# A change to a kernel

A Trainium2 kernel in raw Bass. Each change is traced through the code before it is run; then its result is given, and at the end why.

## The inputs

From the reference program:

~~~python
D_MODEL = 1024
BATCH = 1
SEQ = 512
DEPTH = 1
MLA_HEADS = 8
MLA_NOPE = 64
MLA_ROPE = 32
MLA_V = 64
MLA_QK = MLA_NOPE + MLA_ROPE
MLA_Q_RANK = 384
MLA_KV_RANK = 256
ROPE_THETA = 10000.0
NSA_HEADS = 8
NSA_KV_HEADS = 2
NSA_GROUP = NSA_HEADS // NSA_KV_HEADS
NSA_HEAD_DIM = 64
N_BRANCH = 3
CMP_BLOCK = 32
CMP_STRIDE = 16
CMP_HIDDEN = 128
SEL_BLOCK = 64
SEL_TOP_N = 16
WINDOW = 512
FORCE_SCORE = 1e4
REL_BUCKETS = 32
REL_MAX_DIST = 128
D_FF = 4 * D_MODEL
Q_BLOCK = 128
SEL_Q_BLOCK = 64
EPS = 1e-6
MLA_OUT = MLA_HEADS * MLA_V
NSA_OUT = NSA_HEADS * NSA_HEAD_DIM
MIX_WIDTH = MLA_OUT + NSA_OUT
IN_SPLIT_SIZES = (MLA_Q_RANK, MLA_KV_RANK, MLA_ROPE, NSA_HEADS * NSA_HEAD_DIM,
                  2 * N_BRANCH * NSA_KV_HEADS * NSA_HEAD_DIM, N_BRANCH * NSA_HEADS)
D_IN = sum(IN_SPLIT_SIZES)
kernel_name = "hymba_mla_nsa_hybrid_block"
_drawn_inputs = setup_inputs
def setup_inputs(seed: int = 0) -> dict:
    key = jax.random.key(seed)
    ks = jax.random.split(key, 21)
    L = DEPTH
    def nrm(k, shape, scale):
        return jax.random.normal(k, shape, jnp.float32) * scale
    def gain(k, shape):
        return 1.0 + 0.01 * jax.random.normal(k, shape, jnp.float32)
    return {
        "x": nrm(ks[0], (BATCH, SEQ, D_MODEL), 1.0),
        "ln1_g": gain(ks[1], (L, D_MODEL)),
        "w_in": nrm(ks[2], (L, D_MODEL, D_IN), D_MODEL ** -0.5),
        "mla_cq_norm_g": gain(ks[3], (L, MLA_Q_RANK)),
        "mla_ckv_norm_g": gain(ks[4], (L, MLA_KV_RANK)),
        "mla_w_uq": nrm(ks[5], (L, MLA_Q_RANK, MLA_HEADS * MLA_QK), MLA_Q_RANK ** -0.5),
        "mla_w_ukv": nrm(ks[6], (L, MLA_KV_RANK, MLA_HEADS * (MLA_NOPE + MLA_V)), MLA_KV_RANK ** -0.5),
        "mla_q_gain": gain(ks[7], (L, MLA_QK)),
        "mla_k_gain": gain(ks[8], (L, MLA_QK)),
        "nsa_q_gain": gain(ks[9], (L, NSA_HEAD_DIM)),
        "nsa_k_gain": gain(ks[10], (L, N_BRANCH, NSA_HEAD_DIM)),
        "nsa_cmp_pe": nrm(ks[11], (L, 2, CMP_BLOCK, NSA_HEAD_DIM), 0.1),
        "nsa_cmp_w1": nrm(ks[12], (L, 2, CMP_BLOCK * NSA_HEAD_DIM, CMP_HIDDEN), (CMP_BLOCK * NSA_HEAD_DIM) ** -0.5),
        "nsa_cmp_w2": nrm(ks[13], (L, 2, CMP_HIDDEN, NSA_HEAD_DIM), CMP_HIDDEN ** -0.5),
        "rel_bias": nrm(ks[14], (REL_BUCKETS, NSA_HEADS), 0.5),
        "grp_norm_mla": gain(ks[15], (L, MLA_OUT)),
        "grp_norm_nsa": gain(ks[16], (L, NSA_OUT)),
        "w_o": nrm(ks[17], (L, MIX_WIDTH, D_MODEL), MIX_WIDTH ** -0.5),
        "ln2_g": gain(ks[18], (L, D_MODEL)),
        "w_up": nrm(ks[19], (L, D_MODEL, D_FF), D_MODEL ** -0.5),
        "w_down": nrm(ks[20], (L, D_FF, D_MODEL), D_FF ** -0.5),
    }
def setup_inputs(seed=0):
    import zlib
    import numpy as np
    out = dict(_drawn_inputs(seed))
    spreads = {}
    factors = {'ln1_g': 4.749,
     'mla_cq_norm_g': 8.0,
     'mla_ckv_norm_g': 7.623,
     'mla_q_gain': 8.0,
     'mla_k_gain': 8.0,
     'nsa_q_gain': 8.0,
     'nsa_k_gain': 8.0,
     'grp_norm_mla': 8.0,
     'grp_norm_nsa': 8.0,
     'ln2_g': 7.643}
    for name, (base, spread) in spreads.items():
        noise = np.random.default_rng([zlib.crc32(name.encode()), seed]).standard_normal(out[name].shape)
        drawn = base * np.exp(spread * noise) if base else spread * noise
        out[name] = __import__('jax').numpy.asarray(drawn.astype(out[name].dtype))
    for name, factor in factors.items():
        out[name] = (out[name] * factor).astype(out[name].dtype)
    return out
~~~

## The kernel

This version passes the check below. Parts that the changes do not touch are left out, as marked.

~~~python
from contextlib import ExitStack
import concourse.bass as bass
import numpy as np
from concourse import mybir
F32 = mybir.dt.float32
F32R = mybir.dt.float32r
ALU = mybir.AluOpType
ACT = mybir.ActivationFunctionType
AX = mybir.AxisListType
P = 128
D_MODEL, SEQ, D_FF = 1024, 512, 4096
NT = SEQ // P
KD = D_MODEL // P
HEADS = 8
NOPE, ROPE, QK, VD = 64, 32, 96, 64
Q_RANK, KV_RANK = 384, 256
# ... lines 17 to 21 left out
EPS = 1e-6
# ... lines 23 to 33 left out
N_UP = D_FF // P
RAW, RING = 3, 5
STARTED = 4
PAIRS = (N_UP - STARTED) // 2
STEPS = N_UP // 4
# ... lines 39 to 50 left out
    def add(what, count, width, split=True, first=0):
        out.extend((what, i, width, split) for i in range(first, count))
# ... lines 53 to 75 left out
PIECES = weight_pieces()
PIECE_AT = {(what, i): n for n, (what, i, _, _) in enumerate(PIECES)}
X_AGAIN = PIECE_AT["w1", 3]
APART = PIECE_AT["up", 0]
SPLIT_AT = {n: m for m, n in enumerate(n for n, p in enumerate(PIECES) if p[3] and n != APART)}
SPLITS = list(SPLIT_AT)
N_WEIGHTS = PIECE_AT["P", 0]
G_AT = ["G3", "G4", "G1", "G7"]
COPIES = {}
SP_COPIES = list(range(9, 25))
# ... lines 86 to 92 stand in the diff
TAP = CMP_STRIDE + SEQ + CMP_STRIDE
NEAR = 640
# ... lines 95 to 101 left out
    def mark(self, key=0):
        self.count += self.step
        self.known[self.name, key] = self.count
        return self.sem, self.step
    def at(self, key=0):
        return self.sem, self.known.get((self.name, key), self.step)
UNITS = [("mla", t, h) for t in range(NT) for h in range(HEADS)]
# ... lines 109 to 150 left out
def last_user(piece):
    what, i, _, _ = PIECES[piece]
# ... lines 153 to 204 left out
for _kind, _ in OUTS:
# ... lines 206 to 219 left out
def build(nc, a, out, known):
    with ExitStack() as ctx:
        base = (nc.sbuf_base + 63) // 64 * 64
        top = [base]
        def place(name, cols, dt=F32, at=None, parts=P):
            off = top[0] if at is None else at
            if at is None:
                top[0] += cols * 4
            assert off + cols * 4 <= nc.sbuf_usable_end, (name, off)
            return nc.alloc_sbuf_tensor_at(name, [parts, cols], dt, offset=off)[:, :]
        def psum(name):
            return ctx.enter_context(nc.psum_tensor(name, [P, 512], F32))[:, :]
        def signal(name, step=1):
            return Signal(nc, ctx, name, known, step)
        x_pad = place("x", NT * (D_MODEL + 4)).rearrange("p (t d) -> p t d", t=NT)
        x, x_eps, x_square = x_pad[:, :, 0:D_MODEL], x_pad[:, :, D_MODEL:D_MODEL + 1], x_pad[:, :, 0:D_MODEL + 1]
        raw = place("raw", RAW * 1024).rearrange("p (s n) -> p s n", s=RAW)
        w_hi = place("w_hi", RING * 1024, F32R).rearrange("p (s n) -> p s n", s=RING)
        w_lo = place("w_lo", RING * 1024, F32R).rearrange("p (s n) -> p s n", s=RING)
        act_hi = place("act_hi", KD * SEQ, F32R).rearrange("p (k s) -> p k s", k=KD)
# ... lines 240 to 245 left out
        r_nk = top[0]
# ... lines 247 to 271 left out
        c_row = place("c_row", NT * (Q_RANK + KV_RANK), at=r_mla + 4096).rearrange("p (t n) -> p t n", t=NT)
# ... lines 273 to 277 left out
        c_lo = place("c_lo", 5 * SEQ, F32R, at=r_bias + 5 * SEQ * 4).rearrange("p (k s) -> p k s", k=5)
        x_later = place("x_t", (NT - 1) * D_MODEL, at=r_work).rearrange("p (t k s) -> p t k s", t=NT - 1, k=KD)
# ... lines 280 to 285 stand in the diff
        qk_out = place("qk_out", HEADS * QK, at=base + 6144)
        qk_sq = place("qk_sq", HEADS * QK, at=base + 9216)
# ... lines 288 to 323 left out
        g_tmp = [place(f"g_tmp{e}", 512, at=at).rearrange("p (k s) -> p k s", k=4)
# ... lines 325 to 327 left out
        def halves_of(n):
            if n == APART:
                return apart_hi, apart_lo
            m = SPLIT_AT[n] % RING
            return w_hi[:, m, :], w_lo[:, m, :]
        def quads(tile, width=4):
            return tile.rearrange("p (c n) -> p c n", c=width)
        def job_halves(d):
# ... lines 336 to 338 left out
            k, cols = ((0, 0), (4, 2 * P), (0, 2 * P))[d - RING]
# ... lines 340 to 350 left out
        def rows_factor(g):
            if g in G_AT:
                return g_all[:, G_AT.index(g), 0, :, :], g_all[:, G_AT.index(g), 1, :, :]
# ... lines 354 to 360 stand in the diff
            return n_q[:, :, (2 + half) * P:(3 + half) * P]
        def pair_slots(p):
# ... lines 363 to 386 left out
        ss_ln, rs_ln = stat(NT), stat(NT)
# ... lines 388 to 394 left out
        neg_rs, gain1 = stat(NT), stat(KD)
        banks = [psum(f"bank{i}") for i in range(8)]
# ... lines 397 to 403 stand in the diff
        consts_in, gainc_in, gain1_in = signal("consts_in", 16), signal("gainc_in", 16), signal("gain1_in", 16)
        onehot_in, vec_out = signal("onehot_in", 16), signal("vec_out", 16)
# ... lines 406 to 409 left out
        hi_done, lo_done = signal("hi_done"), signal("lo_done")
        piece_used, taps_used = signal("piece_used"), signal("taps_used")
        dense_done, turned = signal("dense_done"), signal("turned")
        scores, mixed = signal("scores"), signal("mixed")
        pair_hi, pair_lo = signal("pair_hi"), signal("pair_lo")
        squares, copied, turn_hi = signal("squares"), signal("copied"), signal("turn_hi")
# ... lines 416 to 418 left out
        summed, scaled, turn_lo = signal("summed"), signal("scaled"), signal("turn_lo")
        lows, dve_pt, o_used = signal("lows"), signal("dve_pt"), signal("o_used")
        mixed_last = signal("mixed_last")
        dve_step, x2_done, sq_done, factor_lo = signal("dve_step"), signal("x2_done"), signal("sq_done"), signal("factor_lo")
        part_in, factor_diff, job_used = signal("part_in"), signal("factor_diff"), signal("job_used")
        rows_kept, g_kept, g_sum, g_hi, g_lo, uv_done = signal("rows_kept"), signal("g_kept"), signal("g_sum"), signal("g_hi"), signal("g_lo"), signal("uv_done")
        weight_diff, pair_kept, pair_out, pair_relu = signal("weight_diff"), signal("pair_kept"), signal("pair_out"), signal("pair_relu")
        y_done = signal("y_done")
        rsqrt_done, pool_step, roped = signal("rsqrt_done"), signal("pool_step"), signal("roped")
        mix_done = signal("mix_done")
        vec_dram = nc.dram_tensor("bias_by_distance", [HEADS, VEC], F32, kind="Internal").ap()
        sums_dram = nc.dram_tensor("down_sums", [len(SUM_JOBS), P, 1024], F32, kind="Internal").ap()
# ... lines 431 to 436 left out
        def raw_free(n):
            what, i, _, split = PIECES[n]
# ... lines 439 to 447 left out
        def used_by(n):
            what, i, _, _ = PIECES[n]
# ... lines 450 to 472 left out
        def pair_banks(p):
            x_, z_ = (D, S)[p % 2]
            return x_, z_, T[p % 2][:, 0:2 * P]
        def latent_bank(t):
            return (S + O)[t]
# ... lines 478 to 500 left out
        def copy_quadrants(engine, kind, k):
            if kind == "up":
                engine.dma_start(up_sums[k], a["w_pairs"][k // 2, 0]).then_inc(*up_copied[k // BATCH].mark(k))
# ... lines 504 to 521 stand in the diff
                    sp.wait_ge(*raw_free(n - RAW))
                if what == "quad" and n + 1 - RAW >= PIECE_AT["quad", (0, 0)]:
                    j = PIECES[n - RAW]
                    if j[0] == "quad":
                        sp.wait_ge(*dve_step.at(("w_diff", j[1][1])))
                if what == "sum" and PIECES[n - RAW][0] == "quad":
                    sp.wait_ge(*dve_step.at(("w_diff", PIECES[n - RAW][1][1])))
                if what == "sum":
                    k = SUM_JOBS.index(i)
                    sp.wait_ge(*sum_added[k % 4].at(k))
                    source = sums_dram[k]
                elif what in ("A", "B"):
                    k = 2 * i + int(what == "B")
                    sp.wait_ge(*up_added[k // BATCH].at(BATCH * (k // BATCH) + BATCH - 1))
# ... lines 536 to 542 stand in the diff
                if n == X_AGAIN:
                    sp.wait_ge(*turned.at(("orow", "mla", NT - 1)))
                    for t in range(2):
                        sp.dma_start(x[:, t, :], a["x"][t * P:(t + 1) * P, :]).then_inc(*x_back.mark(t))
                if n == PIECE_AT["wo", 5]:
                    sp.wait_ge(*mixed.at(LAST_OF[OUTS.index(("win", 3))]))
                    for t in range(2, NT):
                        sp.dma_start(x[:, t, :], a["x"][t * P:(t + 1) * P, :]).then_inc(*x_rest.mark(t))
                if n == 4:
                    sp.dma_start(gain_c, a["gain_c"]).then_inc(*gainc_in.mark())
                if n == 6:
                    sp.dma_start(consts[:, P:CONST_LOADED], a["consts"][:, P:]).then_inc(*consts_in.mark())
# ... lines 555 to 563 left out
            sp.wait_ge(*y_out.at(Y_ORDER[-1]))
        @block.gpsimd
        def _(pool):
            pool.memset(half_neg, -0.5).then_inc(*pool_step.mark("half"))
            pool.memset(x_eps, (D_MODEL * EPS) ** 0.5).then_inc(*pool_step.mark("eps"))
# ... lines 569 to 571 left out
            def rsqrt(key, out_, in_, width, after=None):
                pool.tensor_scalar(in_, in_, 1.0 / width, EPS, ALU.mult, ALU.add).then_inc(*pool_step.mark(("ms", key)))
                pool.wait_ge(*pool_step.at(("ms", key)))
                n = in_.shape[1]
# ... lines 576 to 582 stand in the diff
            pool.dma_start(onehot, a["onehot"]).then_inc(*onehot_in.mark("table"))
            def latent_rsqrt(b, t):
                c, width = (t, Q_RANK) if b == "cq" else (NT + t, KV_RANK)
                pool.wait_ge(*squares.at((b, t)))
# ... lines 587 to 590 left out
            pool.tensor_scalar(const("g_q"), const("g_q"), -float(QK) ** -0.5, 1.0, ALU.mult, ALU.mult).then_inc(*pool_step.mark("gq"))
            pool.tensor_scalar(const("g_nq"), const("g_nq"), -float(HD) ** -0.5, 1.0, ALU.mult, ALU.mult).then_inc(*pool_step.mark("gnq"))
# ... lines 593 to 699 left out
                pool.tensor_tensor(rs_ln[:, t:t + 1], ss_ln[:, t:t + 1], half_neg[:, 0:1], ALU.pow).then_inc(*rsqrt_done.mark(("ln2", t)))
# ... lines 701 to 712 left out
            for p in range(PAIRS):
                pool.wait_ge(*dense_done.at(("A", p)))
                add_half(2 * p)
                pool.wait_ge(*dense_done.at(("B", p)))
                add_half(2 * p + 1)
            for h in range(2 * PAIRS, 2 * len(SUM_JOBS)):
                pool.wait_ge(*job_free(1 + (h - 2 * PAIRS) * 5 // 4))
# ... lines 720 to 731 stand in the diff
                    act.wait_ge(*used_by(SPLITS[SPLIT_AT[n] - RING]))
                if PIECES[n][0] == "wo":
                    act.wait_ge(*consts_in.at())
                    for j, gain in enumerate(group_gains(n)):
                        ins = act.activation(hi[:, 512 * j:512 * j + 512], raw[:, n % RAW, 512 * j:512 * j + 512], ACT.Copy, scale=gain)
                elif PIECES[n][0] in IN_BLOCKS:
                    if n == 0:
# ... lines 739 to 744 stand in the diff
                else:
                    ins = act.activation(hi[:, 0:width], raw[:, n % RAW, 0:width], ACT.Copy)
                ins.then_inc(*hi_done.mark(n))
            def after(group):
                for n in SPLIT_AFTER.get(group, ()):
                    split_hi(n)
            def to_hi(key, dst, cols, width):
# ... lines 752 to 755 left out
                act.activation(dst, src, ACT.Copy).then_inc(*turn_hi.mark(key))
            def ln1_square(t):
                act.wait_ge(*x_in[t].at())
# ... lines 759 to 795 stand in the diff
                act.wait_ge(*dense_done.at(key))
                act.wait_ge(*squares.at(("ckv", t - 1) if t else ("cq", NT - 1)))
                act.activation(square[:, KV_RANK:KV_RANK + ROPE], bank[:, KV_RANK:KV_RANK + ROPE], ACT.Square, scale=rs, accum_out=ss_kr[:, t:t + 1]).then_inc(*squares.mark(("kr", t)))
                act.activation(square[:, 0:KV_RANK], bank[:, 0:KV_RANK], ACT.Square, scale=rs, accum_out=ss_c[:, NT + t:NT + t + 1]).then_inc(*squares.mark(key))
                act.activation(kr[:, t, :], bank[:, KV_RANK:KV_RANK + ROPE], ACT.Copy, scale=rs).then_inc(*copied.mark(("kr", t)))
                act.activation(c_row[:, t, Q_RANK:], bank[:, 0:KV_RANK], ACT.Copy, scale=rs).then_inc(*copied.mark(key))
# ... lines 802 to 812 stand in the diff
            split_hi(SPLITS[10])
            latent_hi("cq", 2)
# ... lines 815 to 911 left out
            def pair_his(n):
                if n in PAIR_KEYS:
                    t = PAIR_KEYS[n]
                    cols = slice(t * P, (t + 1) * P)
# ... lines 916 to 959 left out
            def ln_his(t, halves=range(2)):
                for half in halves:
                    to_hi(("ln2", t, half), act_hi[:, 4 * half:4 * half + 4, t * P:(t + 1) * P], 4, P)
# ... lines 963 to 1010 left out
            def factor_hi_of(g, a):
                act.wait_ge(*g_sum.at((g, a)))
                if g == "G6":
                    act.wait_ge(*dense_done.at(("up", STARTED - 1)))
                act.activation(rows_factor(g)[0][:, :, a * P:(a + 1) * P], g_part(g, a), ACT.Copy).then_inc(*g_hi.mark((g, a)))
# ... lines 1016 to 1025 left out
            def keep(p):
                if p >= 2:
                    act.wait_ge(*pair_out.at(("diagonal", p - 2)))
                act.wait_ge(*dense_done.at(("A", p)))
                act.activation(pair_sum(p), pair_banks(p)[1].rearrange("p (h s) -> p h s", h=2), ACT.Copy).then_inc(*pair_kept.mark(p))
# ... lines 1031 to 1033 left out
            def diagonal_square(p):
                act.wait_ge(*pair_out.at(("diagonal", p)))
                squared(("diagonal", p), diagonal(p), -1.0)
# ... lines 1037 to 1051 stand in the diff
                act.wait_ge(*dense_done.at(key))
                act.activation(a_all[:, f, :], up_bank(f), ACT.Relu).then_inc(*relu_done.mark(f))
                act.wait_ge(*relu_done.at(f))
# ... lines 1055 to 1098 left out
        def _(dve):
            def split_lo(n):
                width, (hi, lo) = PIECES[n][2], halves_of(n)
                dve.wait_ge(*hi_done.at((n, 0) if PIECES[n][0] in IN_BLOCKS else n))
                if PIECES[n][0] == "wo":
                    for j, gain in enumerate(group_gains(n)):
                        cols = slice(512 * j, 512 * j + 512)
                        ins = dve.scalar_tensor_tensor(lo[:, cols], raw[:, n % RAW, cols], gain,
                                                       hi[:, cols].bitcast(F32), ALU.mult, ALU.subtract)
                elif PIECES[n][0] in IN_BLOCKS:
# ... lines 1109 to 1114 stand in the diff
                else:
                    ins = dve.tensor_tensor(lo[:, 0:width], raw[:, n % RAW, 0:width],
                                            hi[:, 0:width].bitcast(F32), ALU.subtract)
                ins.then_inc(*lo_done.mark(n))
            def after(group):
                for n in SPLIT_AFTER.get(group, ()):
                    split_lo(n)
            def to_lo(key, dst, hi, cols):
                dve.wait_ge(*turn_hi.at(key))
                src = TD[bank_of("T", key)][:, 0:cols * P].rearrange("p (k s) -> p k s", k=cols)
# ... lines 1125 to 1135 stand in the diff
                    dve.wait_ge(*turned.at(("ln2", t + 2, 1)))
                ins = dve.scalar_tensor_tensor(ln2_row[:, t % 2, cols], x[:, t, cols], rs_ln[:, t:t + 1], gain_ln2[:, cols], ALU.mult, ALU.mult)
                if cols.stop == D_MODEL:
                    ins.then_inc(*scaled.mark(("ln2", t)))
            def ln_lows(t, name, halves=range(2)):
                for half in halves:
                    if name == "ln2" and t >= 2:
                        dve.wait_ge(*rows_kept.at((t, half)))
                    to_lo((name, t, half), act_lo[:, 4 * half:4 * half + 4, t * P:(t + 1) * P],
                          act_hi[:, 4 * half:4 * half + 4, t * P:(t + 1) * P], 4)
# ... lines 1146 to 1160 stand in the diff
                dve.tensor_copy(bias_vec[:, lo:hi], TD[bank_of("T", ("vec", j))][32 * j:32 * j + 8, 0:hi - lo]).then_inc(*dve_step.mark(f"vec{j}"))
# ... lines 1162 to 1179 stand in the diff
            latent_lo("cq", 1)
            for j in range(4):
# ... lines 1182 to 1189 left out
            def head_sums(name, t):
                n = QK if name == "uq" else NOPE
                dve.wait_ge(*squares.at((name, t, 1)))
# ... lines 1193 to 1357 left out
            def pair_los(n):
                if n - 1 in PAIR_KEYS:
                    t = PAIR_KEYS[n - 1]
                    cols = slice(t * P, (t + 1) * P)
# ... lines 1362 to 1368 left out
                if n - 1 in PAIR_QUERIES:
                    t = PAIR_QUERIES[n - 1]
                    dst = q_pairs[t % 2]
                    cols = slice(t * P, (t + 1) * P)
# ... lines 1373 to 1516 left out
            dve.wait_ge(*rsqrt_done.at(("mix", 1, 0)))
            dve.wait_ge(*turned.at(("mix", 1, 2)))
            dve.tensor_scalar(mix_row[:, 1, :], o_nsa[:, 0, :], rs_mix[:, NT:NT + 1], None, ALU.mult).then_inc(*mixed_last.mark())
            def factor_sum(g, a):
# ... lines 1521 to 1528 stand in the diff
                    ins = dve.tensor_tensor(dst, late(0), late(1), ALU.subtract)
                elif g == "G4":
                    dve.tensor_copy(dst, early(0)).then_inc(*g_kept.mark(a))
                    dve.wait_ge(*g_kept.at(a))
                    ins = dve.tensor_tensor(dst, early(1), dst, ALU.subtract)
                elif g == "G6":
                    ins = dve.scalar_tensor_tensor(dst, early(0), -1.0, late(0), ALU.mult, ALU.subtract)
                else:
                    ins = dve.scalar_tensor_tensor(dst, early(1), -1.0, late(1), ALU.mult, ALU.subtract)
                ins.then_inc(*g_sum.mark((g, a)))
            def factor_low(g, a):
                hi, lo = (h[:, :, a * P:(a + 1) * P] for h in rows_factor(g))
                dve.wait_ge(*g_hi.at((g, a)))
                dve.tensor_tensor(lo, g_part(g, a), hi.bitcast(F32), ALU.subtract).then_inc(*g_lo.mark((g, a)))
# ... lines 1543 to 1554 left out
            def cross_out(p):
                x_, _, _ = pair_banks(p)
                dve.wait_ge(*pair_kept.at(p))
                dve.tensor_tensor(cross(p), halves(x_)[:, ::-1, :], pair_sum(p), ALU.add).then_inc(*pair_out.mark(("cross", p)))
            def first_out(p):
                w_ = pair_banks(p)[2]
                z = pair_sum(p)
                dve.wait_ge(*dense_done.at(("D", p)))
# ... lines 1563 to 1565 left out
            def diagonal_out(p):
                x_, _, _ = pair_banks(p)
                dve.wait_ge(*dense_done.at(("B", p)))
                dve.wait_ge(*pair_out.at(("first", p)))
                dve.tensor_tensor(diagonal(p), halves(x_), pair_sum(p), ALU.add).then_inc(*pair_out.mark(("diagonal", p)))
            def row_diffs(i):
# ... lines 1572 to 1601 stand in the diff
            after(("up", 2))
            diff_lo(1)
            after(("up", 3))
            def weight_difference(i):
                for q in (0, 3):
                    n = PIECE_AT["quad", (q, i)]
                    dve.wait_ge(*raw_in[n % RAW].at(n))
                if i:
                    dve.wait_ge(*lo_done.at(("m1", i - 1)))
                else:
                    dve.wait_ge(*dense_done.at(("D", PAIRS - 2)))
                n = PIECE_AT["quad", (0, i)]
                dve.tensor_tensor(w_diff, quads(raw[:, n % RAW, :]), quads(raw[:, (n + 1) % RAW, :]), ALU.subtract).then_inc(*dve_step.mark(("w_diff", i)))
# ... lines 1615 to 1721 left out
        def _(pe):
# ... lines 1723 to 1737 left out
            def piece(what, i):
                n = PIECE_AT[what, i]
                pe.wait_ge(*lo_done.at(n))
                return halves_of(n)
# ... lines 1742 to 1774 left out
            def expand(name, t, c):
# ... lines 1776 to 1785 left out
                ins.then_inc(*dense_done.mark(key))
            def turn_heads(name, t):
                pe.wait_ge(*roped.at((name, t)))
                for half in range(2):
                    turn((name, t, half), [qk_out[:, (4 * half + h) * QK:(4 * half + h + 1) * QK] for h in range(4)],
                         (copied, ("turned", (name, t, half))))
# ... lines 1792 to 1803 stand in the diff
                    ins.then_inc(*dense_done.mark((name, t)))
                elif t == NT - 1:
# ... lines 1806 to 1818 left out
            for n in (512, 512, 256):
                pe.matmul(latent_bank(NT - 1)[:, 0:n], warm[:, 0:P], warm[:, 0:n], start=True, stop=True)
# ... lines 1821 to 1828 stand in the diff
                for t in range(NT):
                    latent_part("ckv", i, t)
# ... lines 1831 to 1836 left out
            def query_part(i, t):
                if i == 0:
                    pe.wait_ge(*copied.at(("ckv", t)))
# ... lines 1840 to 1921 left out
            def mix_pair(n):
                kind, t, _ = UNITS[n]
# ... lines 1924 to 1992 left out
            def project_out(g, t, c, j):
                key = ("wo", g, t, c)
                if j == 0:
                    take("D", key, (x2_done, (g, t, c)))
                    pe.wait_ge(*turn_lo.at(("mix", g, t)))
# ... lines 1998 to 2003 left out
                                (h[:, k * 512:(k + 1) * 512], l[:, k * 512:(k + 1) * 512]), j == 0 and k == 0, j == 1 and k == 1)
                if j:
# ... lines 2006 to 2011 stand in the diff
                for k in ks:
                    ws = slice(k * P, (k + 1) * P)
                    pe.matmul(dst, h[:, ws], act_hi[:, k, cols], start=k == 0, stop=False)
                    pe.matmul(dst, h[:, ws], act_lo[:, k, cols], start=False, stop=False)
                    ins = pe.matmul(dst, l[:, ws], act_hi[:, k, cols], start=False, stop=k == KD - 1)
                return ins
            last = len(UNITS)
            for n in range(last + 10):
# ... lines 2020 to 2048 left out
                    project_out(*job)
                for t in (3, 2):
                    if n - N_MLA == LN2_AT[t][2]:
# ... lines 2052 to 2074 stand in the diff
                for k in range(KD // 2):
                    pe.matmul(dst, h[:, k * P:(k + 1) * P], g_h[:, k, :], start=start and k == 0, stop=False, skip_group_check=onto)
                    pe.matmul(dst, h[:, k * P:(k + 1) * P], g_l[:, k, :], start=False, stop=False, skip_group_check=onto)
                    ins = pe.matmul(dst, l[:, k * P:(k + 1) * P], g_h[:, k, :], start=False, stop=k == KD // 2 - 1, skip_group_check=onto)
# ... lines 2079 to 2101 stand in the diff
                    pe.wait_ge(*g_sum.at(("G6", 0)))
                pe.wait_ge(*lo_done.at(("d", p)))
                pair_product(w_, d_halves[p % 2], "G1").then_inc(*dense_done.mark(("D", p)))
            def last_products(p):
                x_ = pair_banks(p)[0]
                if p == 0:
                    pe.wait_ge(*g_lo.at(("G7", 0)))
                    pe.wait_ge(*g_lo.at(("G6", 0)))
# ... lines 2110 to 2112 left out
                pair_product(x_[:, 0:2 * P], (h[:, 512:1024], l[:, 512:1024]), "G7", start=False, onto=True).then_inc(*dense_done.mark(("B", p)))
            def job(d):
# ... lines 2115 to 2120 left out
                closes, onto = i == STEPS - 1, m in ("m6", "m7")
                for t in range(2):
# ... lines 2123 to 2150 left out
                                    (h[:, ws, :], l[:, ws, :]), opens and j == 0, closes and j == 1, onto)
                    if i == STEPS - 1:
# ... lines 2153 to 2159 stand in the diff
                    own_products(p + 1)
                else:
# ... lines 2162 to 2174 left out
    half = ROPE // 2
# ... lines 2176 to 2184 left out
    return np.eye(P, dtype=np.float32), mask, rope.reshape(P, -1), onehot
def kernel(**inputs):
# ... lines 2187 to 2192 left out
    weights = np.zeros((N_WEIGHTS, P, 1024), np.float32)
    for n, (what, i, width, _) in enumerate(PIECES[:N_WEIGHTS]):
        if what in IN_BLOCKS:
            block = np.concatenate([w_in[:, lo:lo + m] for lo, m in IN_BLOCKS[what]], axis=1)
            part = chunks(block[2 * i * P:2 * (i + 1) * P])
        elif what in ("uq", "ukv"):
            part = v["mla_w_" + what][0][i * P:(i + 1) * P]
        elif what == "w1":
            part = chunks(v["nsa_cmp_w1"][0, i // 2, 8 * P * (i % 2):8 * P * (i % 2 + 1)])
        elif what == "wo":
            k, c = 4 * (i // 4) + 2 * (i % 2), i // 2 % 2
            part = chunks(w_o[k * P:(k + 2) * P, 512 * c:512 * (c + 1)])
        else:
            part = chunks(w_up[:, i * P:(i + 1) * P])
        weights[n, :, 0:width] = part.reshape(P, width)
    up = w_up.reshape(2, KD // 2, P, N_UP, P).transpose(3, 2, 0, 1, 4)[STARTED:].reshape(PAIRS, 2, P, 2, 512)
# ... lines 2209 to 2219 left out
    x_t = v["x"][0].reshape(NT, P, KD, P).transpose(0, 3, 2, 1).reshape(NT, P, D_MODEL)
# ... lines 2221 to 2227 left out
    for _ in range(2):
        nc = bacc.Bacc("TRN2", target_bir_lowering=False, num_devices=1)
        ins = {k: nc.dram_tensor(k, x.shape, mybir.dt.from_np(x.dtype), kind="ExternalInput").ap() for k, x in arrays.items()}
# ... lines 2231 to 2234 left out
~~~

## The check

Each version is built for the chip and then run in the instruction-level simulator with its race detector on. The run must end, and the outputs must be finite and agree with the reference within bounds. A version can fail by a data race, a semaphore race, a deadlock, NaN or inf, wrong values, a read of memory that it has not written, or a refusal by the build. The simulator fills memory that was never written with NaN and refuses most reads of bytes that still belong to an earlier tile.

## Change 1, to the kernel above

~~~diff
--- before.py
+++ after.py
@@ -86,7 +86,8 @@
 COPIES_ALL = [("up", k) for k in range(2 * PAIRS)] + [("down", k) for k in range(len(SUM_JOBS))]
 for _n, _copy in zip(SP_COPIES, COPIES_ALL):
     COPIES.setdefault(_n, []).append(_copy)
-TURNED_AT = {0: [(0, 0)], 2: [(1, 0), (2, 0), (3, 0)], 3: [(0, 1)], 4: [(1, 1), (2, 1), (3, 1)]}
+X_PARTS = {t: [(0, 2), (2, 4), (4, 8)] if t == 0 else [(0, 4), (4, 8)] for t in range(NT)}
+TURNED_AT = {0: [(0, 0)], 1: [(0, 1)], 2: [(1, 0), (2, 0), (3, 0)], 3: [(0, 2)], 4: [(1, 1), (2, 1), (3, 1)]}
 ROWS_AT = {4: (0, 1), 5: (2, 3)}
 UNIT_COPIES = {2 * _i: _copy for _i, _copy in enumerate(COPIES_ALL[len(SP_COPIES):])}
 Y_ORDER = [(0, 1), (1, 1), (2, 0), (3, 0), (2, 1), (3, 1), (0, 0), (1, 0)]
@@ -280,6 +281,7 @@
         x_first = place("x_first", D_MODEL, at=r_mk + 24576).rearrange("p (k s) -> p k s", k=KD)
         x_t = [x_first] + [x_later[:, t, :, :] for t in range(NT - 1)]
         ln_sq = place("ln_sq", D_MODEL + 1, at=r_mk + 16384)
+        ln_sq_v = place("ln_sq_v", D_MODEL, at=r_nk)
         ln2_row = place("ln2_row", 2 * D_MODEL, at=r_mk).rearrange("p (b n) -> p b n", b=2)
         ln2_sq = place("ln2_sq", D_MODEL + 1, at=r_mk + 8192)
         qk_row = place("qk_row", 2 * HEADS * QK, at=base).rearrange("p (b n) -> p b n", b=2)
@@ -354,7 +356,7 @@
             k, cols = {"B11": (0, 0), "B22": (4, 2 * P), "G6": (0, 2 * P)}[g]
             return act_hi[:, k:k + 4, cols:cols + 2 * P], act_lo[:, k:k + 4, cols:cols + 2 * P]
         def g_part(g, a):
-            return g_tmp[{"G1": 0, "G4": 1, "G7": 2, "G3": 3, "G6": 5 - a}[g]]
+            return g_tmp[{"G1": 0, "G4": 1, "G7": 2, "G3": 5 - 2 * a, "G6": 5 - a}[g]]
         def kept_rows(t, half):
             if t == NT - 1:
                 return bias[:, 0:4, half * P:(half + 1) * P]
@@ -397,7 +399,8 @@
         D, T, S, O = banks[0:2], banks[2:4], banks[4:6], banks[6:8]
         TD = T + D
         x_in = [signal(f"x_in{t}", 16) for t in range(NT)]
-        xt_in = [[signal(f"xt_in{t}{half}", 16) for half in range(2)] for t in range(NT)]
+        xt_in = [[signal(f"xt_in{t}{part}", 16) for part in range(len(X_PARTS[t]))] for t in range(NT)]
+        first_half_in = signal("first_half_in", 16)
         x_back, x_rest = signal("x_back", 16), signal("x_rest", 16)
         raw_in = [signal(f"raw_in{s}", 16) for s in range(RAW)]
         ident_in = signal("ident_in", 16)
@@ -504,18 +507,17 @@
             else:
                 m, step = SUM_JOBS[k]
                 engine.dma_start(sums_dram[k], a["w_down"][SUMS[m][0], step]).then_inc(*sum_copied[k // 8].mark(k))
-        first_piece_in = raw_in[0].mark(0)
         block = ctx.enter_context(nc.Block())
         @block.sync
         def _(sp):
             def load_x(t):
                 sp.dma_start(x[:, t, :], a["x"][t * P:(t + 1) * P, :]).then_inc(*x_in[t].mark())
-            def load_turned(t, half):
-                ks = slice(4 * half, 4 * half + 4)
-                sp.dma_start(x_t[t][:, ks, :], a["x_t"][t].rearrange("p (k s) -> p k s", k=KD)[:, ks, :]).then_inc(*xt_in[t][half].mark())
+            def load_turned(t, part):
+                ks = slice(*X_PARTS[t][part])
+                sp.dma_start(x_t[t][:, ks, :], a["x_t"][t].rearrange("p (k s) -> p k s", k=KD)[:, ks, :]).then_inc(*xt_in[t][part].mark())
             for n, (what, i, width, split) in enumerate(PIECES):
-                for t, half in TURNED_AT.get(n, ()):
-                    load_turned(t, half)
+                for t, part in TURNED_AT.get(n, ()):
+                    load_turned(t, part)
                 for t in ROWS_AT.get(n, ()):
                     load_x(t)
                 if n >= RAW:
@@ -536,7 +538,11 @@
                     source = up_sums[k]
                 else:
                     source = a["w_pairs"][i, 0] if what == "P" else a["w_down"][i[0], i[1]] if what == "quad" else a["weights"][n, :, 0:width]
-                if n:
+                if n == 0:
+                    half = width // 2
+                    sp.dma_start(raw[:, 0, 0:half], source[:, 0:half]).then_inc(*first_half_in.mark())
+                    sp.dma_start(raw[:, 0, half:width], source[:, half:width]).then_inc(*raw_in[0].mark(0))
+                else:
                     sp.dma_start(raw[:, n % RAW, 0:width], source).then_inc(*raw_in[n % RAW].mark(n))
                 for copy in COPIES.get(n, ()):
                     copy_quadrants(sp, *copy)
@@ -576,7 +582,7 @@
                 pool.tensor_tensor(out_, in_, half_neg[0:in_.shape[0], 0:n], ALU.pow).then_inc(*rsqrt_done.mark(key))
             pool.wait_ge(*pool_step.at("half"))
             for t in range(NT):
-                pool.wait_ge(*squares.at(("ln1", t)))
+                pool.wait_ge(*(dve_step if t % 2 else squares).at(("ln1", t)))
                 pool.tensor_tensor(rs_ln[:, t:t + 1], ss_ln[:, t:t + 1], half_neg[:, 0:1], ALU.pow).then_inc(*rsqrt_done.mark(("ln1", t)))
             pool.wait_ge(*rsqrt_done.at(("ln1", NT - 1)))
             pool.tensor_scalar(neg_rs, rs_ln, -1.0, 1.0, ALU.mult, ALU.mult).then_inc(*pool_step.mark("neg"))
@@ -720,12 +726,14 @@
                 add_half(h)
         @block.scalar
         def _(act):
-            act.dma_start(raw[:, 0, 0:PIECES[0][2]], a["weights"][0, :, 0:PIECES[0][2]]).then_inc(*first_piece_in)
             act.dma_start(gain1, a["ln1_g"]).then_inc(*gain1_in.mark())
             act.dma_start(ident, a["consts"][:, 0:P]).then_inc(*ident_in.mark())
             def split_hi(n):
                 width, hi = PIECES[n][2], halves_of(n)[0]
-                act.wait_ge(*raw_in[n % RAW].at(n))
+                if n == 0:
+                    act.wait_ge(*first_half_in.at())
+                else:
+                    act.wait_ge(*raw_in[n % RAW].at(n))
                 if n == APART:
                     act.wait_ge(*mix_done.at((0, NT - 1)))
                 elif SPLIT_AT[n] >= RING:
@@ -739,6 +747,8 @@
                         act.wait_ge(*gain1_in.at())
                     for j, gain in enumerate(norm_gains(n)):
                         cols = slice(j * width // 2, (j + 1) * width // 2)
+                        if n == 0 and j:
+                            act.wait_ge(*raw_in[0].at(0))
                         ins = act.activation(hi[:, cols], raw[:, n % RAW, cols], ACT.Copy, scale=gain)
                         if j == 0:
                             ins.then_inc(*hi_done.mark((n, 0)))
@@ -759,37 +769,34 @@
                 if t == 0:
                     act.wait_ge(*pool_step.at("eps"))
                 if t:
-                    act.wait_ge(*squares.at(("ln1", t - 1)))
+                    act.wait_ge(*squares.at(("ln1", 0)))
                 act.activation(ln_sq, x_square[:, t, :], ACT.Square, scale=D_MODEL ** -0.5, accum_out=ss_ln[:, t:t + 1]).then_inc(*squares.mark(("ln1", t)))
-            def ln1_hi(t, half):
-                act.wait_ge(*xt_in[t][half].at())
-                act.activation(act_hi[:, 4 * half:4 * half + 4, t * P:(t + 1) * P], x_t[t][:, 4 * half:4 * half + 4, :],
-                               ACT.Copy).then_inc(*turn_hi.mark(("ln1", t, half)))
+            def ln1_hi(t, part):
+                ks = slice(*X_PARTS[t][part])
+                act.wait_ge(*xt_in[t][part].at())
+                act.activation(act_hi[:, ks, t * P:(t + 1) * P], x_t[t][:, ks, :], ACT.Copy).then_inc(*turn_hi.mark(("ln1", t, part)))
             act.wait_ge(*pool_step.at("half"))
             act.activation(neg_rs, half_neg[:, 0:NT], ACT.Copy)
             ln1_hi(0, 0)
             split_hi(SPLITS[0])
+            ln1_hi(0, 1)
             split_hi(SPLITS[1])
             for t in range(1, NT):
                 ln1_hi(t, 0)
             split_hi(SPLITS[2])
-            ln1_hi(0, 1)
+            ln1_hi(0, 2)
             split_hi(SPLITS[3])
             for t in range(1, NT):
                 ln1_hi(t, 1)
             ln1_square(0)
-            ln1_square(1)
             split_hi(SPLITS[4])
-            ln1_square(2)
-            ln1_square(3)
-            def cq_out(t):
+            def cq_square(t):
                 key = ("cq", t)
                 act.wait_ge(*dense_done.at(key))
                 if t:
                     act.wait_ge(*squares.at(("cq", t - 1)))
                 act.wait_ge(*rsqrt_done.at(("ln1", t)))
                 act.activation(square[:, 0:Q_RANK], latent_bank(t)[:, 0:Q_RANK], ACT.Square, scale=rs_ln[:, t:t + 1], accum_out=ss_c[:, t:t + 1]).then_inc(*squares.mark(key))
-                act.activation(c_row[:, t, 0:Q_RANK], latent_bank(t)[:, 0:Q_RANK], ACT.Copy, scale=rs_ln[:, t:t + 1]).then_inc(*copied.mark(key))
             def ckv_out(t):
                 key = ("ckv", t)
                 bank, rs = latent_bank(t), rs_ln[:, t:t + 1]
@@ -802,11 +809,14 @@
             def latent_hi(name, t):
                 lo, n = (0, 3) if name == "cq" else (3, 2)
                 to_hi((name, t), c_hi[:, lo:lo + n, t * P:(t + 1) * P], n, P)
-            for m in (5, 6, 7):
+            cq_square(0)
+            ln1_square(2)
+            cq_square(1)
+            split_hi(SPLITS[5])
+            cq_square(2)
+            cq_square(3)
+            for m in (6, 7, 8):
                 split_hi(SPLITS[m])
-            for t in range(NT):
-                cq_out(t)
-            split_hi(SPLITS[8])
             split_hi(SPLITS[9])
             latent_hi("cq", 0)
             latent_hi("cq", 1)
@@ -1037,15 +1047,18 @@
             ln_his(1, [0])
             to_hi(("mix", 1, 0), act_hi[:, 4:8, 0:P], 4, P)
             ln_his(1, [1])
-            for g in ("G1", "G4", "G7"):
+            for g in ("G3", "G1", "G4"):
                 factor_hi_of(g, 1)
-            after(("wo", 1, 0, 0))
+            split_hi(PIECE_AT["up", 2])
+            factor_hi_of("G7", 1)
+            split_hi(PIECE_AT["up", 3])
             ln_square(0)
-            after(("wo", 1, 0, 1))
+            split_hi(PIECE_AT["P", 0])
+            factor_hi_of("G3", 0)
+            split_hi(PIECE_AT["A", 0])
+            ln_his(0)
             diff_hi(0)
-            ln_his(0)
-            factor_hi_of("G3", 1)
-            for g in ("G4", "G1", "G7", "G3"):
+            for g in ("G4", "G1", "G7"):
                 factor_hi_of(g, 0)
             for f in range(STARTED):
                 key = ("up", f)
@@ -1109,6 +1122,7 @@
                     for j, gain in enumerate(norm_gains(n)):
                         cols = slice(j * width // 2, (j + 1) * width // 2)
                         if j:
+                            ins.then_inc(*lo_done.mark((n, 0)))
                             dve.wait_ge(*hi_done.at(n))
                         ins = dve.scalar_tensor_tensor(lo[:, cols], raw[:, n % RAW, cols], gain,
                                                        hi[:, cols].bitcast(F32), ALU.mult, ALU.subtract)
@@ -1125,11 +1139,22 @@
                 if key[0] == "mix":
                     src = backwards(src)
                 dve.tensor_tensor(dst, src, hi.bitcast(F32), ALU.subtract).then_inc(*turn_lo.mark(key))
-            def ln1_low(t, half):
-                ks, cols = slice(4 * half, 4 * half + 4), slice(t * P, (t + 1) * P)
-                dve.wait_ge(*turn_hi.at(("ln1", t, half)))
+            def ln1_low(t, part):
+                ks, cols = slice(*X_PARTS[t][part]), slice(t * P, (t + 1) * P)
+                dve.wait_ge(*turn_hi.at(("ln1", t, part)))
                 dve.tensor_tensor(act_lo[:, ks, cols], x_t[t][:, ks, :], act_hi[:, ks, cols].bitcast(F32),
-                                  ALU.subtract).then_inc(*turn_lo.mark(("ln1", t, half)))
+                                  ALU.subtract).then_inc(*turn_lo.mark(("ln1", t, part)))
+            def row_square(t):
+                dve.wait_ge(*x_in[t].at())
+                if t == 3:
+                    dve.wait_ge(*dve_step.at(("ln1", 1)))
+                dve.tensor_tensor_reduce(ln_sq_v, x[:, t, :], x[:, t, :], 1.0 / D_MODEL, EPS, ALU.mult, ALU.add,
+                                         ss_ln[:, t:t + 1]).then_inc(*dve_step.mark(("ln1", t)))
+            def cq_copy(t):
+                dve.wait_ge(*squares.at(("cq", t)))
+                dve.wait_ge(*rsqrt_done.at(("ln1", t)))
+                dve.tensor_scalar(c_row[:, t, 0:Q_RANK], latent_bank(t)[:, 0:Q_RANK], rs_ln[:, t:t + 1], None,
+                                  ALU.mult).then_inc(*dve_step.mark(("cq_row", t)))
             def ln2_rows(t, cols=slice(0, D_MODEL)):
                 dve.wait_ge(*rsqrt_done.at(("ln2", t)))
                 if t + 2 < NT:
@@ -1146,15 +1171,23 @@
             dve.memset(warm, 1.0).then_inc(*dve_step.mark("warm"))
             ln1_low(0, 0)
             split_lo(SPLITS[0])
+            ln1_low(0, 1)
             split_lo(SPLITS[1])
             for t in range(1, NT):
                 ln1_low(t, 0)
             split_lo(SPLITS[2])
-            ln1_low(0, 1)
+            ln1_low(0, 2)
             split_lo(SPLITS[3])
             for t in range(1, NT):
                 ln1_low(t, 1)
+            row_square(1)
+            cq_copy(0)
             split_lo(SPLITS[4])
+            row_square(3)
+            cq_copy(1)
+            split_lo(SPLITS[5])
+            cq_copy(2)
+            cq_copy(3)
             def vec_out_of(j):
                 lo, hi = 512 * j, min(512 * (j + 1), VEC)
                 dve.wait_ge(*turned.at("vec"))
@@ -1162,18 +1195,20 @@
             def latent_row(name, t):
                 lo, hi, c = (0, Q_RANK, t) if name == "cq" else (Q_RANK, Q_RANK + KV_RANK, NT + t)
                 dve.wait_ge(*rsqrt_done.at((name, t)))
-                dve.wait_ge(*copied.at((name, t)))
+                dve.wait_ge(*(dve_step.at(("cq_row", t)) if name == "cq" else copied.at((name, t))))
                 dve.scalar_tensor_tensor(c_row[:, t, lo:hi], c_row[:, t, lo:hi], rs_c[:, c:c + 1], gain_c[:, lo:hi],
                                          ALU.mult, ALU.mult).then_inc(*scaled.mark((name, t)))
             def latent_lo(name, t):
                 lo, n = (0, 3) if name == "cq" else (3, 2)
                 at = (slice(None), slice(lo, lo + n), slice(t * P, (t + 1) * P))
                 to_lo((name, t), c_lo[at], c_hi[at], n)
-            for m in (5, 6, 7):
-                split_lo(SPLITS[m])
             dve.wait_ge(*gainc_in.at())
-            for t in range(NT):
-                latent_row("cq", t)
+            latent_row("cq", 0)
+            latent_row("cq", 1)
+            split_lo(SPLITS[6])
+            latent_row("cq", 2)
+            latent_row("cq", 3)
+            split_lo(SPLITS[7])
             split_lo(SPLITS[8])
             split_lo(SPLITS[9])
             latent_lo("cq", 0)
@@ -1521,8 +1556,10 @@
                 late = lambda half: kept_rows(a + 2, half)
                 early = lambda half: TD[bank_of("T", ("ln2", a, half))].rearrange("p (k s) -> p k s", k=4)
                 dst = g_part(g, a)
-                if a == 0 and g != "G6":
+                if a == 0 and g in ("G1", "G4", "G7"):
                     dve.wait_ge(*g_lo.at((g, 1)))
+                if (g, a) == ("G6", 0):
+                    dve.wait_ge(*g_lo.at(("G3", 0)))
                 if g == "G1":
                     ins = dve.tensor_tensor(dst, early(0), late(1), ALU.add)
                 elif g == "G3":
@@ -1572,30 +1609,31 @@
                 dve.wait_ge(*sq_done.at(("diagonal", 2 * i - 1) if i else STARTED - 1))
                 dve.tensor_tensor(quadrant((0, 1), i), quadrant((0, 0), i), quadrant((0, 1), i), ALU.subtract)
                 dve.tensor_tensor(quadrant((1, 0), i), quadrant((1, 0), i), quadrant((1, 1), i), ALU.subtract).then_inc(*uv_done.mark(i))
+            factor_sum("G3", 1)
             ln_lows(1, "ln2", [0])
             mix_lows(1, 0)
             ln_lows(1, "ln2", [1])
             for g in ("G1", "G4", "G7", "G6"):
                 factor_sum(g, 1)
+            split_lo(PIECE_AT["up", 2])
             residual(1, 0, 0)
-            after(("wo", 1, 0, 0))
             residual(1, 0, 1)
+            split_lo(PIECE_AT["up", 3])
+            factor_low("G3", 1)
+            factor_sum("G3", 0)
             ln2_rows(0)
-            after(("wo", 1, 0, 1))
+            split_lo(PIECE_AT["P", 0])
+            factor_low("G3", 0)
+            split_lo(PIECE_AT["A", 0])
+            ln_lows(0, "ln2")
+            for g in ("G4", "G1", "G7"):
+                factor_low(g, 1)
             diff_of(0)
             for g in ("G4", "G1", "G7"):
-                factor_low(g, 1)
+                factor_sum(g, 0)
             diff_lo(0)
-            ln_lows(0, "ln2")
-            factor_sum("G3", 1)
             for g in ("G4", "G1", "G7"):
-                factor_sum(g, 0)
-            factor_low("G3", 1)
-            factor_low("G4", 0)
-            factor_sum("G3", 0)
-            factor_low("G1", 0)
-            factor_low("G7", 0)
-            factor_low("G3", 0)
+                factor_low(g, 0)
             factor_sum("G6", 0)
             after(("up", 1))
             diff_of(1)
@@ -1792,12 +1830,14 @@
             def latent_part(name, i, t):
                 n = BLOCK_COLS[name]
                 dst = latent_bank(t)[:, 0:n]
-                pe.wait_ge(*turn_lo.at(("ln1", t, i // 2)))
+                pe.wait_ge(*turn_lo.at(("ln1", t, i // 2 if t else min(i, 2))))
                 if name == "ckv" and i == 0:
-                    pe.wait_ge(*copied.at(("cq", t)))
-                h, l = piece(name, i)
+                    pe.wait_ge(*dve_step.at(("cq_row", t)))
+                n_piece = PIECE_AT[name, i]
+                h, l = halves_of(n_piece)
                 for j in range(2):
                     k = 2 * i + j
+                    pe.wait_ge(*lo_done.at(n_piece if j else (n_piece, 0)))
                     ins = three(dst, (act_hi[:, k, t * P:(t + 1) * P], act_lo[:, k, t * P:(t + 1) * P]), n,
                                 (h[:, j * n:(j + 1) * n], l[:, j * n:(j + 1) * n]), k == 0, k == KD - 1)
                 if i == 3:
@@ -1821,8 +1861,8 @@
             for t in range(NT):
                 for i in range(2):
                     latent_part("cq", i, t)
-            for i in (2, 3):
-                for t in range(NT):
+            for t in range(NT):
+                for i in (2, 3):
                     latent_part("cq", i, t)
             pe.wait_ge(*ident_in.at())
             for i in range(4):
@@ -2006,6 +2046,7 @@
                     ins.then_inc(*dense_done.mark(key))
                 elif t == WO_LAST[g]:
                     used(ins, "wo", i)
+            late_rows, early_rows = slice(2 * P, SEQ), slice(0, 2 * P)
             def up(f, cols, ks=range(KD)):
                 dst = up_bank(f)[:, cols]
                 h, l = piece("up", f)
@@ -2052,23 +2093,18 @@
                         turn_ln("ln2", t, kind="D")
                 if n == last + 6:
                     pe.wait_ge(*turn_lo.at(("ln2", 2, 1)))
-                    up(0, slice(2 * P, SEQ))
-                    up(1, slice(2 * P, SEQ), range(KD // 2))
+                    up(0, late_rows)
+                    up(1, late_rows, range(KD // 2))
             turn_ln("ln2", 1)
             turn_mix(1, 0)
-            up(1, slice(2 * P, SEQ), range(KD // 2, KD))
+            up(1, late_rows, range(KD // 2, KD))
             for c in range(2):
                 for j in range(2):
                     project_out(1, 0, c, j)
-            pe.wait_ge(*turn_lo.at(("ln2", 1, 1)))
-            up(0, slice(P, 2 * P))
-            up(1, slice(P, 2 * P))
-            up(2, slice(P, SEQ))
+            up(2, late_rows)
+            up(3, late_rows, range(KD // 2))
             turn_ln("ln2", 0)
-            up(3, slice(P, SEQ))
-            pe.wait_ge(*turn_lo.at(("ln2", 0, 1)))
-            for f in range(STARTED):
-                up(f, slice(0, P)).then_inc(*dense_done.mark(("up", f)))
+            up(3, late_rows, range(KD // 2, KD))
             def pair_product(dst, w, g, start=True, onto=False):
                 g_h, g_l = rows_factor(g)
                 h, l = w
@@ -2079,23 +2115,32 @@
                 return ins
             def own_products(p):
                 x_ = pair_banks(p)[0]
-                if p == 0:
-                    for g in ("G3", "G4"):
-                        pe.wait_ge(*g_lo.at((g, 0)))
-                    pe.wait_ge(*x2_done.at((1, 0, 1)))
-                elif p == 1:
+                if p == 1:
                     pe.wait_ge(*relu_done.at(1))
                 else:
                     pe.wait_ge(*pair_out.at(("diagonal", p - 2)))
                 h, l = piece("P", p)
                 pair_product(x_[:, 0:2 * P], (h[:, 512:1024], l[:, 512:1024]), "G4")
                 pair_product(x_[:, 2 * P:4 * P], (h[:, 0:512], l[:, 0:512]), "G3", start=False, onto=True).then_inc(*dense_done.mark(("P", p)))
+            def first_own_products(late):
+                x_, z_, _ = pair_banks(0)
+                h, l = piece("P", 0)
+                if late:
+                    pe.wait_ge(*x2_done.at((1, 0, 1)))
+                    pe.wait_ge(*g_lo.at(("G3", 0)))
+                    pair_product(x_[:, 2 * P:4 * P], (h[:, 0:512], l[:, 0:512]), "G3")
+                    h, l = piece("A", 0)
+                    pair_product(z_[:, 0:2 * P], (h[:, 0:512], l[:, 0:512]), "B22")
+                else:
+                    pe.wait_ge(*g_lo.at(("G4", 0)))
+                    pair_product(x_[:, 0:2 * P], (h[:, 512:1024], l[:, 512:1024]), "G4", start=False, onto=True).then_inc(*dense_done.mark(("P", 0)))
             def sum_products(p):
                 _, z_, w_ = pair_banks(p)
                 if p >= 2:
                     pe.wait_ge(*pair_out.at(("first", p - 2)))
                 h, l = piece("A", p)
-                pair_product(z_[:, 0:2 * P], (h[:, 0:512], l[:, 0:512]), "B22")
+                if p:
+                    pair_product(z_[:, 0:2 * P], (h[:, 0:512], l[:, 0:512]), "B22")
                 pair_product(z_[:, 2 * P:4 * P], (h[:, 512:1024], l[:, 512:1024]), "B11").then_inc(*dense_done.mark(("A", p)))
                 if p == 0:
                     pe.wait_ge(*g_lo.at(("G1", 0)))
@@ -2153,7 +2198,12 @@
                         ins.then_inc(*mixed.mark((m, t)))
                     elif t == 1:
                         ins.then_inc(*job_used.mark(d))
-            own_products(0)
+            first_own_products(True)
+            for t in (1, 0):
+                pe.wait_ge(*turn_lo.at(("ln2", t, 1)))
+            for f in range(STARTED):
+                up(f, early_rows).then_inc(*dense_done.mark(("up", f)))
+            first_own_products(False)
             for p in range(PAIRS):
                 sum_products(p)
                 if p + 1 < PAIRS:
~~~

### Trace

1. Hunks in order.
   - `X_PARTS`/`TURNED_AT`: x_t row tile 0 loads in three parts.
   - `ln_sq_v`: 4096 bytes at `r_nk`.
   - `g_part`: G3 uses g_tmp[3] (a=1) or g_tmp[5] (a=0).
   - Signals: `xt_in` per part, new `first_half_in`.
   - SP issues piece 0 as two halves; the Act DMA goes.
   - Pool alternates `dve_step` and `squares`.
   - `split_hi` waits by half for n=0.
   - Act keeps row squares 0 and 2 and the cq squares; DVE takes rows 1 and 3 and the cq copies.
   - Act and DVE tails reordered, with explicit splits of up2, up3, P0, A0.
   - `split_lo` marks `(n, 0)`.
   - PE: `latent_part` waits by half, cq loops swap, `up` is cut into late/early rows, `first_own_products` splits pair 0.

2. Parts of x_t. For t=0, slices 0:2, 2:4, 4:8 load at n=0, 1, 3. PE uses `i // 2 if t else min(i, 2)`: i=0 reads k 0,1 (part 0), i=1 reads 2,3 (part 1), i=2,3 read 4..7 (part 2). For t=3, i=1 gives part 0 (0:4) and i=2 part 1. All three are marked by `ln1_low(0, 0..2)`. Every read is covered.

3. Piece 0. Can two DMAs blur one count? The first raises only `first_half_in` to 16, the second only raw_in[0] to 16. Act's j=0 waits the first, and `if n == 0 and j` waits the second. The slot's next tenant, n=3, waits `raw_free(0)`, raising raw_in[0] to 32. DVE's j=0 follows `hi_done (0, 0)`, j=1 follows `hi_done.at(n)`, so its raw reads inherit the DMA waits. Each half has its own increment.

4. `lo_done (n, 0)`. The j=0 instruction receives it just before j=1 is built; the j=1 instruction gets `mark(n)`, so no instruction carries both. PE waits `(n, 0)` for j=0 and n for j=1; column halves j*n match the split halves. Waits elsewhere go by key, so the larger count is absorbed.

5. Row squares. Act's sum is x²/1024 plus the extra column, (1024·EPS)/1024 = EPS. DVE gives `1.0 / D_MODEL` with EPS as the reduction seed: the same value. Both inputs are the same SBUF row, one quadrant, legal on the Vector engine. Row 3 rewrites `ln_sq_v` after waiting `("ln1", 1)`; Act's row 2 waits squares `("ln1", 0)`. Pool waits DVE for t=1,3 and Act for t=0,2. The builder's acceptance of `tensor_tensor_reduce` is not visible. Other tenants of `r_nk` are in left-out lines.

6. Does this crossing of engines cycle?
   - Act: square 0, split 4, cq_square(0), ln1_square(2), cq_square(1), split 5, cq_square(2), cq_square(3), splits 6, 7, 8.
   - DVE: row 1, cq_copy(0), lo 4, row 3, cq_copy(1), lo 5, copies 2 and 3.
   - cq_square(1) needs Pool's rs 1, hence row 1, already ahead. cq_copy(0) needs cq_square(0), which needs PE's cq t=0, hence lows 0..3 only. cq_square(3) needs row 3, behind lo 4, whose hi precedes it. cq_copy(2) follows lo 5, whose hi precedes cq_square(2).
   - Split 5 needs piece 0 used at t=3, i=0; splits 7 and 8 need pieces 2 and 3 used at t=3, still in that order after the loop swap.
   - Split 9 needs ckv 0 used, which needs `cq_row` 3, ahead of DVE's latent rows. No cycle.

7. PSUM banks of the latents. Act squares the bank, and DVE's copy waits `squares.at(("cq", t))`, so the two never meet on one bank. PE's ckv i=0 overwrites after `dve_step.at(("cq_row", t))`, which follows both readers. `latent_row` waits `cq_row` before its in-place work, covering the same-engine read after write. The removed `copied` cq marks have no printed waiter left.

8. Scratch g_tmp. G3,0 and G6,0 share g_tmp[5]. G6,0 waits `g_lo.at(("G3", 0))`; that low follows `g_hi`, so both readers are finished. G6,1 keeps g_tmp[4]; G3,1 is alone in g_tmp[3]. G4/G1/G7 with a=0 still wait `g_lo (g, 1)`. Both G3 buffers are written earlier than before; which bytes they alias (lines 325-327) is left out. The inputs `late(0)`, `late(1)` were waited for through `rows_kept` in `ln_lows` for t≥2.

9. Tail order.
   - PE: project_out(1,0,..), up2 late, up3 late k 0..3, turn ln2 0, up3 late k 4..7, G3, B22, early ups, G4.
   - Act: G3/G1/G4 hi, up2, G7, up3, ln_square(0), P0, G3,0, A0, ln_his(0), diff_hi(0).
   - DVE: sums a=1, lo up2, residuals, lo up3, G3 low 1, G3 sum 0, ln2_rows(0), lo P0, G3 low 0, lo A0, ln_lows(0).
   - up3 low precedes ln2_rows(0), which the turn needs; ln_square(0) needs the residuals, which need only lo up2 first. G3,0 hi needs a sum placed before ln2_rows(0). diff_hi(0) needs diff_of(0), after lows that wait only on earlier Act work. The ring waits reach back five splits, to wo pieces consumed by project_out. It drains.

10. Could explicit splits double or drop a piece that `SPLIT_AFTER` holds? That table is left out; DVE's next `after` is `("up", 1)`, consistent with these four being the old wo groups.

11. PSUM accumulation. up3 late is a group left open over the turn, which writes another bank. Early rows restart the bank with `start` at k=0; the PSUM notes of the Trainium skill say this clears bits over the 2 KiB bank, not data, and the late group is closed by then. In x_ of pair 0, G3 starts and clears the whole bank; G4 with `start=False` finds its columns clear and overwrites. G7 later adds there, as intended. z_: B22 closes before B11 starts, and nothing printed adds to B22's columns.

12. Removed waits. own_products(0) had G3,0, G4,0 and x2_done; the late half waits x2_done and G3,0, the early half G4,0. x2_done (1,0,1) guards D[0] and D[1] before both new writes. The up early rows wait turn_lo (1,1) and (0,1). B22 reads act rows 2 and 3, k 4..7, which G6 (k 0..3) does not overwrite; G6's hi waits `("up", 3)`, after all late reads.

13. Weighing. No printed line fails. The riskiest new accesses are the earlier g_tmp[5] write, closed against its named sharer by `dve.wait_ge(*g_lo.at(("G3", 0)))`, and `ln_sq_v` at `r_nk`, whose neighbours are unseen. A pass is expected, with a data race through an alias as the main alternative.

Verdict before the run: it passes the check (chance of passing: 77 in 100).

### Result

The version passed the check. It also gave the right result on a Trainium2 chip.

## Why change 1 passed

A near version failed with a data race:

~~~text
PsumBankConflict: PSUM bank conflict (core 0): Activation READ(bank4) and the earlier DVE READ(bank4) both use PSUM bank 4, partitions 0-31, and nothing orders them: the earlier instruction is DVE instruction #21 and engine Activation is only synchronized with DVE instructions through #15.
[cut]
~~~

From that version to this one:

~~~diff
--- before.py
+++ after.py
@@ -1152,5 +1152,5 @@
                                          ss_ln[:, t:t + 1]).then_inc(*dve_step.mark(("ln1", t)))
             def cq_copy(t):
-                dve.wait_ge(*dense_done.at(("cq", t)))
+                dve.wait_ge(*squares.at(("cq", t)))
                 dve.wait_ge(*rsqrt_done.at(("ln1", t)))
                 dve.tensor_scalar(c_row[:, t, 0:Q_RANK], latent_bank(t)[:, 0:Q_RANK], rs_ln[:, t:t + 1], None,
@@ -1833,5 +1833,4 @@
                 pe.wait_ge(*turn_lo.at(("ln1", t, i // 2 if t else min(i, 2))))
                 if name == "ckv" and i == 0:
-                    pe.wait_ge(*squares.at(("cq", t)))
                     pe.wait_ge(*dve_step.at(("cq_row", t)))
                 n_piece = PIECE_AT[name, i]
~~~

The easiest place to break is the split of the cq drain between two engines. `cq_square(t)` on Act and `cq_copy(t)` on DVE both read `latent_bank(t)`. For t=0 that is `(S + O)[0]`, bank 4 by `S` = `banks[4:6]`.

In the near version DVE waited for `dense_done.at(("cq", t))` and `rsqrt_done.at(("ln1", t))`, both of which Act waits for too, so nothing ordered the two reads. The message names this: "Activation READ(bank4) and the earlier DVE READ(bank4)", with DVE #21 unordered against an Act synchronized only through #15. The pair for t=0 is likely `cq_copy(0)` and `cq_square(0)`.

Here `dve.wait_ge(*squares.at(("cq", t)))` lets the copy start only when Act's square has completed, since the increment sits on that activation. PE's ckv overwrite waits `dve_step.at(("cq_row", t))`. That copy comes after the square, so the separate wait on squares could go from PE. Act's later ckv reads follow PE's overwrite.

The deciding rule, in the Trainium skill's PSUM page and in the message, is that two engines may not be in one bank and quadrant at once, reads against reads included. The near version on a chip: not run.

The trace in hindsight. The forecast was right. Step 7 decided it, quoting the squares wait and noting that the two engines never meet on one bank.

Step 9 has one false phrase: the residuals "need only lo up2 first". DVE also has `factor_sum("G3", 1)`, `ln_lows` for tile 1, `mix_lows(1, 0)` and the four sums G1, G4, G7, G6 ahead of them, and `project_out(1, 0, c, j)` waits `turn_lo.at(("mix", g, t))`. The order still drains.

Steps 5, 8 and 10 left open `tensor_tensor_reduce`, the neighbours at `r_nk`, the g_tmp aliases and `SPLIT_AFTER`. The pass shows that the build accepts the instruction and that no fault arises from the others in the simulator. The chip run gave the right result.

To carry over. When one engine's two reads of a PSUM bank are split between Act and DVE, check that one read waits for the other's completion, not just for the matmul, and that PE's overwrite waits for the later reader.
